# A change to a kernel

A Trainium2 kernel in raw Bass. Each change is traced through the code before it is run; then its result is given, and at the end why.

## The inputs

From the reference program:

~~~python
D_MODEL = 1024
BATCH = 1
SEQ = 2048
DEPTH = 1
DEC_BATCH = 1
DEC_SEQ = 32
PAST_LEN = 512
CHUNK = 64
PAST_CHUNKS = 8
ATT_WINDOW = PAST_CHUNKS * CHUNK
BAND = ATT_WINDOW + CHUNK
MIX_W = D_MODEL
ATT_W = MIX_W // 2
CONV_W = MIX_W - ATT_W
HEAD_DIM = 64
N_HEADS = ATT_W // HEAD_DIM
REL_CLIP = 128
N_REL = 2 * REL_CLIP + 1
CONV_WIDTH = 31
CONV_HIST = CONV_WIDTH - 1
D_FF = -(-8 * D_MODEL // (3 * 256)) * 256
PLE_DIM = 256
IN_COLS = 3 * ATT_W + 2 * CONV_W
EPS = 1e-6
NEG = -1e30
kernel_name = 'hybrid_chunk_attn_conformer_conv_step'
_drawn_inputs = setup_inputs
def setup_inputs(seed: int = 0) -> dict:
    key = jax.random.key(seed)
    ks = jax.random.split(key, 23)
    rows = min(ATT_WINDOW, PAST_LEN)
    def nrm(k, shape, scale):
        return jax.random.normal(k, shape, jnp.float32) * scale
    return {
        'x_prompt': nrm(ks[0], (BATCH, SEQ, D_MODEL), 1.0),
        'x_sample': nrm(ks[1], (DEC_BATCH, DEC_SEQ, D_MODEL), 1.0),
        'p_prompt': nrm(ks[2], (DEPTH, BATCH, SEQ, PLE_DIM), 1.0),
        'p_sample': nrm(ks[3], (DEPTH, DEC_BATCH, DEC_SEQ, PLE_DIM), 1.0),
        'cache_k': nrm(ks[4], (DEPTH, DEC_BATCH, rows, N_HEADS, HEAD_DIM), 1.0),
        'cache_v': nrm(ks[5], (DEPTH, DEC_BATCH, rows, N_HEADS, HEAD_DIM), 0.5),
        'state_conv': nrm(ks[6], (DEPTH, DEC_BATCH, CONV_HIST, CONV_W), 0.5),
        'g_mix': 1.0 + nrm(ks[7], (DEPTH, D_MODEL), 0.02),
        'w_in': nrm(ks[8], (DEPTH, D_MODEL, IN_COLS), D_MODEL ** -0.5),
        'q_gain': 1.0 + nrm(ks[9], (DEPTH, HEAD_DIM), 0.02),
        'k_gain': 1.0 + nrm(ks[10], (DEPTH, HEAD_DIM), 0.02),
        'rel_bias': nrm(ks[11], (DEPTH, N_HEADS, N_REL), 0.1),
        'conv_w': nrm(ks[12], (DEPTH, CONV_WIDTH, CONV_W), CONV_WIDTH ** -0.5),
        'conv_b': nrm(ks[13], (DEPTH, CONV_W), 0.01),
        'conv_ln_g': 1.0 + nrm(ks[14], (DEPTH, CONV_W), 0.02),
        'conv_ln_b': nrm(ks[15], (DEPTH, CONV_W), 0.01),
        'w_out': nrm(ks[16], (DEPTH, MIX_W, D_MODEL), MIX_W ** -0.5),
        'g_ffn': 1.0 + nrm(ks[17], (DEPTH, D_MODEL), 0.02),
        'w_gate_up': nrm(ks[18], (DEPTH, D_MODEL, 2 * D_FF), D_MODEL ** -0.5),
        'w_down': nrm(ks[19], (DEPTH, D_FF, D_MODEL), D_FF ** -0.5),
        'g_ple': 1.0 + nrm(ks[20], (DEPTH, D_MODEL), 0.02),
        'w_ple_gate': nrm(ks[21], (DEPTH, D_MODEL, D_MODEL), D_MODEL ** -0.5),
        'w_ple_proj': nrm(ks[22], (DEPTH, PLE_DIM, D_MODEL), PLE_DIM ** -0.5),
    }
def setup_inputs(seed=0):
    import zlib
    import numpy as np
    out = dict(_drawn_inputs(seed))
    spreads = {}
    factors = {'q_gain': 31.469,
     'rel_bias': 8.0,
     'conv_b': 7.398,
     'conv_ln_g': 6.148,
     'conv_ln_b': 25.997,
     'g_ffn': 4.444,
     'g_ple': 64.0}
    for name, (base, spread) in spreads.items():
        noise = np.random.default_rng([zlib.crc32(name.encode()), seed]).standard_normal(out[name].shape)
        drawn = base * np.exp(spread * noise) if base else spread * noise
        out[name] = __import__('jax').numpy.asarray(drawn.astype(out[name].dtype))
    for name, factor in factors.items():
        out[name] = (out[name] * factor).astype(out[name].dtype)
    return out
~~~

## The kernel

This version passes the check below. Parts that the changes do not touch are left out, as marked.

~~~python
from contextlib import ExitStack
import concourse.bass as bass
from concourse import mybir
F32 = mybir.dt.float32
F32R = mybir.dt.float32r
ACT = mybir.ActivationFunctionType
ALU = mybir.AluOpType
AX = mybir.AxisListType
P = 128
D = 1024
SEQ, DEC = 2048, 32
NT = SEQ + DEC
NB = 5
N = NT // NB
KD = D // P
AW = 512
CT = AW // P
HEADS, HD = 8, 64
CHUNK, PAST = 64, 512
TAPS, HIST = 31, 30
FF = 2816
KF = FF // P
PLE = 256
KP = PLE // P
EPS = 1e-6
NEG = -1e30
TG = 104
NG = N // TG
V_GMIX, V_GFFN, V_GPLE, V_GQ, V_GK, V_CB, V_LG, V_LB, V_CW = 0, 8, 16, 24, 25, 26, 30, 34, 38
NVEC = V_CW + CT * TAPS
GPAD = HIST + SEQ + HIST + DEC
BW = 5 * P
EXT = 767
ORDER = (1, 2, 3, 4, 0)
QKV = 12
def build(nc, t):
    with ExitStack() as ctx:
        def sb(name, shape, dt=F32, until=None):
            return (until or ctx).enter_context(nc.sbuf_tensor(name, shape, dt))
        def dram(name, shape, dt):
            return nc.dram_tensor(name, shape, dt, kind="Internal").ap()
        c = {
            "vec": sb("vec", [P, NVEC]), "ones": sb("ones", [P, P]), "ident": sb("ident", [P, P]),
            "eps": sb("eps", [P, 1]), "gq8": sb("gq8", [P, 1]),
            "y": sb("y", [P, CT, N]),
        }
        s = {
            "qh2": dram("qh2_d", (HEADS * P, NT), F32), "ql2": dram("ql2_d", (HEADS * P, NT), F32),
            "k2": dram("k2_d", (HEADS * P, NT), F32),
            "ck2": dram("ck2_d", (HEADS * P, PAST), F32), "cv2": dram("cv2_d", (PAST, HEADS * P), F32),
            "v2": dram("v2_d", (NT, HEADS * P), F32),
            "uh": dram("uh_d", ((NB - 1) * P, KD * N), F32), "ul": dram("ul_d", ((NB - 1) * P, KD * N), F32),
            "mh": dram("mh_d", (AW, NT), F32), "ml": dram("ml_d", (AW, NT), F32),
            "w_glu": dram("w_glu_lo", (8 * P, D), F32), "w_out": dram("w_out_lo", (D, D), F32), "w_gu": dram("w_gu_lo", (2 * FF, D), F32),
            "w_down": dram("w_down_lo", (D, FF), F32), "w_ple": dram("w_ple_lo", (D, D + PLE), F32),
        }
        c["x_in"] = [ctx.enter_context(nc.semaphore(f"x_in{k}")) for k in range(KD)]
        c["uh"], c["ul"] = (sb(n, [P, KD, N], F32R) for n in ("uh", "ul"))
        c["wres"] = sb("wres", [P, 2 * QKV, KD * P], F32R)
        c["x"], c["z8"] = (sb(n, [P, KD, N]) for n in ("x", "z8"))
        for n in ("mix_in", "first_in", "second_in", "first_split", "hi_done", "lo_done", "used", "cv_mm", "cv_xc",
                  "cv_sq", "cv_sd"):
            c[n] = ctx.enter_context(nc.semaphore(n))
        for n, k in (("w_in", 3), ("low_dma", 4), ("mix_out", 2), ("st_g", 2), ("st_qk", 2)):
            c[n] = [ctx.enter_context(nc.semaphore(f"{n}{q}")) for q in range(k)]
        c["psum"] = ctx.enter_context(nc.psum_tensor("psum", [P, 8, 512], F32))
# ... lines 67 to 73 stand in the diff
            project(nc, t, c, s)
            attend(nc, t, c, s, {"w_in": each, "hi_done": QKV + 8, "lo_done": QKV + 8, "used": NB * QKV + 6})
        GLUS = 8 * (NB - 1)
        finish(nc, t, c, s, {"w_in": each + 16 * GLUS // 2, "hi_done": QKV + 8 + GLUS, "lo_done": QKV + 16,
                             "used": NB * QKV + 8 + GLUS, "low_dma": [16 * GLUS // 2] * 2 + [0] * 2})
def places(c):
    w = c["wres"]
    def at(first, slots, pattern, **sizes):
        return w[:, first:first + slots, :].rearrange("p s e -> p (s e)").rearrange(pattern, **sizes)
    c["pth"] = at(4, 3, "p (a t q) -> p a t q", a=2, t=6)
    ends = at(7, 1, "p (x a q) -> p x a q", x=2, a=2)
    c["ath"], c["atl"] = ends[:, 0, :, :], ends[:, 1, :, :]
    c["k2"] = at(8, 4, "p (h n) -> p h n", h=2)
    c["v2"] = at(12, 4, "p (t h d) -> p t h d", h=2, d=P)
    c["qh2"] = at(16, 2, "p (s h q) -> p s h q", s=4, h=2)
    c["ql2"] = at(18, 2, "p (s h q) -> p s h q", s=4, h=2)
    c["ptl"] = at(20, 3, "p (a t q) -> p a t q", a=2, t=6)
    c["kc"] = at(23, 1, "p (h n) -> p h n", h=2)
    flat, x = w[:, :, :].rearrange("p s e -> p (s e)"), c["x"][:, :, :].rearrange("p k n -> p (k n)")
    half = KF // 2
    def tiles(v, first, count, width):
        return v[:, first:first + count * width].rearrange("p (k n) -> p k n", n=width)
    c["bias0"] = x[:, 2 * KD * P:2 * KD * P + 2 * BW].rearrange("p (h n) -> p h n", h=2)
    c["first_sd"] = x[:, KF * P:KF * P + N]
    c["f_raw"] = [tiles(x, first, half, P) for first in (0, half * P)]
    c["f_hi"] = [tiles(flat, first, half, P) for first in (16384, 19840)]
    c["f_lo"] = [tiles(flat, first, half, P) for first in (18432, 14848, 21248, 22656)]
    c["mh"], c["ml"] = (tiles(flat, first, KD, N) for first in (8192, 11520))
    hl = [*(half * N + f * N for f in range(8)), 17792, 24064]
    c["hh"] = lambda f: flat[:, f * N:(f + 1) * N]
    c["hl"] = lambda f: flat[:, hl[f]:hl[f] + N] if f < len(hl) else c["hl_last"][:, :]
def pair_rows(d, hp, c0, width):
    return d[hp * 2 * P:(hp + 1) * 2 * P, c0:c0 + width].rearrange("(hh p) n -> p hh n", hh=2)
def load_queries(sp, c, s, n):
    hp, g = divmod(n, 9)
    wd = DEC if g == 8 else 2 * P
    for dst, src in ((c["qh2"], s["qh2"]), (c["ql2"], s["ql2"])):
        sp.dma_start(dst[:, n % 4, :, 0:wd].bitcast(F32), pair_rows(src, hp, g * 2 * P, wd)).then_inc(c[f"q_in{n % 4}"], 16)
def biases(sp, t, hp, dst, arrived):
    ext = t["ext"]
    sp.dma_start(dst, bass.AP(ext.tensor, P - 1 + 2 * hp * P * EXT, [[EXT - 1, P], [P * EXT, 2], [1, BW]])).then_inc(arrived, 16)
def mix_load(sp, c, s, b):
    for dst, src in ((c["mh"], "mh"), (c["ml"], "ml")):
        sp.dma_start(dst[:, 0:CT, :].bitcast(F32),
                     s[src].rearrange("(k p) n -> p k n", p=P)[:, :, b * N:(b + 1) * N]).then_inc(c["mix_in"], 16)
def unit_rows(of, u):
    kind, half = u["kind"], KF // 2 * P
    if kind in "XY":
        cols = slice((kind == "Y") * CT * P, ((kind == "Y") + 1) * CT * P)
        return of["w_out"][2 * u["pair"] * P:2 * (u["pair"] + 1) * P, cols].rearrange("(m p) c -> p m c", p=P)
    if kind == "O":
        return of["w_out"][u["m"] * P:(u["m"] + 1) * P, :]
    if kind in "GU":
        r = 2 * (u["half"] * (KF // 2) + u["f"]) + (kind == "U")
        return of["w_gu"][r * P:(r + 1) * P, :]
    if kind == "D":
        return of["w_down"][u["m"] * P:(u["m"] + 1) * P, u["half"] * half:(u["half"] + 1) * half]
    return of["w_ple"][u["m"] * P:(u["m"] + 1) * P, :]
def unit_tiles(place, u, kts):
    if u["kind"] in "XY":
        return place[:, 0:kts, :].rearrange("p (m k) c -> p m (k c)", m=2)
    return place[:, 0:kts, :].rearrange("p k c -> p (k c)")
def load_chunk(sp, c, s, hp, g):
    c0, cols = g * 2 * P, slice(hp * 2 * P, (hp + 1) * 2 * P)
    sp.dma_start(c["k2"][:, :, c0:c0 + 2 * P].bitcast(F32), pair_rows(s["k2"], hp, c0, 2 * P)).then_inc(c[f"kv_in{g}"], 16)
    sp.dma_start(c["v2"][:, 2 * g:2 * g + 2, :, :].rearrange("p t h d -> p t (h d)").bitcast(F32),
                 s["v2"][c0:c0 + 2 * P, cols].rearrange("(t p) d -> p t d", p=P)).then_inc(c[f"kv_in{g}"], 16)
def passes(nc, out, w, u, kts, first, last):
    mm = None
    for n, (kw, ku) in enumerate(kts):
        for j, (wp, up) in enumerate(((0, 0), (0, 1), (1, 0))):
            mm = nc.tensor.matmul(out, w[wp](kw), u[up](ku), start=first and n == 0 and j == 0,
                                  stop=last and n == len(kts) - 1 and j == 2)
    return mm
def twins(d, m, x):
    return d[m * 2 * P:(m + 1) * 2 * P, :].rearrange("(p x) n -> x p n", x=2)[x]
def project(nc, t, c, s):
    QK, V0, NU, NC, NG0 = 8, 8, QKV, 16, 6
    PW = PAST // 2
    with ExitStack() as ctx:
        def sb(name, shape, dt=F32):
            return ctx.enter_context(nc.sbuf_tensor("a_" + name, shape, dt))
        def sem(name):
            return ctx.enter_context(nc.semaphore("a_" + name))
        vec, uh, ul, rstd = c["vec"], c["uh"], c["ul"], c["rstd"]
        pairs = c["wres"][:, :, :].rearrange("p (i x) (k c) -> p i x k c", x=2, c=P)
        w_hi, w_lo = pairs[:, :, 0, :, :], pairs[:, :, 1, :, :]
        room = sb("room", [P, 2, KD * P])
        later = rstd[:, 2:, :].rearrange("p b n -> p (b n)")[:, 0:KD * P]
        w_raw = [e.rearrange("p (k c) -> p k c", c=P) for e in (room[:, 0, :], room[:, 1, :], later)]
        znx = room[:, :, 0:2 * N].rearrange("p s (x n) -> p s x n", x=2).bitcast(F32R)
        x, zqk = c["x"], c["z8"]
        g_raw = x[:, :, :].rearrange("p k n -> p (k n)")[:, 0:3 * KD * P].rearrange("p (s e) -> p s e", s=3)
        first_sq = [zqk[:, 0, :], zqk[:, 1, :], zqk[:, 2, :], zqk[:, 3, :]] + [c["y"][:, e, :] for e in range(CT)]
        ssum = sb("ssum", [P, N])
        zn, zsq = c["y"][:, 0:2, :], c["y"][:, 2, :]
        zsh, zsl = sb("zsh", [P, 2, N], F32R), sb("zsl", [P, N], F32R)
        xsq = [c["y"][:, 3, :], sb("xsq", [P, N])[:, :]]
        r48, r48x = sb("r48", [48, N]), sb("r48x", [P, N], F32R)
        sel, selT = sb("sel", [P, 8, 48], F32R), sb("selT", [P, 8, P], F32R)
        early = zqk[:, 4:8, :].rearrange("p k n -> p (k n)")
        sel_f = early[:, 0:3 * P].rearrange("p (u r) -> p u r", r=48)
        selT_z = early[:, 3 * P:3 * P + 8 * P].rearrange("r (u p) -> r u p", p=P)
        selT_f = selT_z[0:16]
        z = sb("z", [P, 2, N])
        vt = sb("vt", [TG, NG, P])
        v2 = sb("v2", [TG, 2, NG, 4, HD], F32R)
        cr, cc = sb("cr", [P, PW]), sb("cc", [P, 2 * PW], F32R)
        zero = sb("zero", [P, CT, HIST])
        psum = c["psum"]
        ps_rs, ps_ss = psum[:, 0, :], psum[:, 1, :]
        ps_bc, ps_vt, acc = psum[:, 2:4, :], psum[:, 4:6, :], psum[:, 6:8, :]
        vec_in, made, filled, shaped, sel_in = (sem(n) for n in ("vec_in", "made", "filled", "shaped", "sel_in"))
        w_in, w_first, hi_first = c["w_in"], sem("w_first"), sem("hi_first")
        FIRST, REST = slice(0, 2 * P), slice(2 * P, KD * P)
        tanh_out, glu_out = sem("tanh_out"), sem("glu_out")
        sq_first = [sem("sq_first0"), sem("sq_first1")]
        hi_done, lo_done, used, u_read = c["hi_done"], c["lo_done"], c["used"], sem("u_read")
# ... lines 192 to 198 stand in the diff
        st_qk = c["st_qk"]
        st_u = sem("st_u")
        st_v, st_vt = [sem("st_v0"), sem("st_v1")], sem("st_vt")
        cr_in, cr_hi, cr_lo, st_cr = sem("cr_in"), sem("cr_hi"), sem("cr_lo"), sem("st_cr")
        passed = sem("passed")
        def kept(bi):
            return ORDER[bi] >= 3
        def qk_stored(bi, j):
            each = [64 if j % 2 == 0 else 32 if kept(e) else 16 for e in range(NB)]
            return CT * sum(each[:bi]) + (j // 2 + 1) * each[bi] if bi >= 0 else 0
        def vt_stored(bi, m):
            return 16 * (CT * sum(kept(e) for e in range(bi)) + m)
        def piece_at(bi, i):
            return 4 * (bi - 1) + (i - 2) // 2 if bi and i in (2, 4, 6, 8) else None
        units = [(bi, i) for bi in range(NB) for i in range(NU if bi < NB - 1 else NU + NG0)]
        def after(bi, i):
            return (bi, i - NU) if i >= NU else (bi - 1, i)
        def zn_at(bi, i):
            e, d = after(bi, i)
            tiles = [[0, 1], [2], [3, 4], [5], [6], [7]] if e == NB - 1 else [[j] for j in range(QK)]
            return [(e, j) for j in tiles[d]] if e >= 0 and d < len(tiles) else []
        def v_at(bi, i):
            if 10 <= i < NU:
                return (bi, i - 10)
            e, d = after(bi, i)
            return (e, d + 2) if d < 2 and e >= 0 else None
        def squares_at(bi, i):
            if bi + 1 == NB:
                return ()
            if bi == 0:
                return (0, 1, 2) if i == 3 else (i - 1,) if 4 <= i <= 8 else ()
            return ((0, 1, 2), (3, 4), (5, 6), (7,))[i - 3] if 3 <= i <= 6 else ()
        def summed_at(bi):
            return 9 if bi == 0 else 8
        def bank(bi, i):
            return ps_bc[:, i, 0:N] if bi == 0 and i < 2 else acc[:, i % 2, 0:N]
        def stored_at(bi, i):
            if bi + 1 == NB:
                return ()
            if bi == 0:
                return (2 * i - 14, 2 * i - 13) if 7 <= i <= 10 else ()
            return (i - 2,) if 2 <= i <= 9 else ()
        def place(i):
            return i if i < NU else (i - NU + 2) % 4
        block = c["block"]
        @block.sync
        def _(sp):
            def weights(i):
                if i >= 3:
                    sp.wait_ge(lo_done, i - 2)
                sp.dma_start(w_raw[i % 3].rearrange("p k c -> p (k c)"),
                             t["w_in"][i * P:(i + 1) * P, :]).then_inc(w_in[i % 3], 16)
            def store_qk(bi, j):
                b, m, q = ORDER[bi], j // 2, j % 2
                cols = slice(b * N, (b + 1) * N)
                sp.wait_ge(znl_out, bi * QK + j + 1)
                if q == 0:
                    for part, d in enumerate((s["qh2"], s["ql2"])):
                        for x_ in range(2):
                            sp.dma_start(twins(d, m, x_)[:, cols], znx[:, 0, part, :].bitcast(F32)).then_inc(st_qk[0], 16)
                else:
                    sp.dma_start(s["k2"][m * 2 * P:(m + 1) * 2 * P, cols].rearrange("(p x) n -> p x n", x=2),
                                 znx[:, 1, :, :].bitcast(F32)).then_inc(st_qk[1], 16)
                    if kept(bi):
                        sp.dma_start(t["o_k"][m * P:(m + 1) * P, cols], zn[:, 1, :]).then_inc(st_qk[1], 16)
            def store_v(bi, m):
                rows = slice(ORDER[bi] * N, (ORDER[bi] + 1) * N)
                sp.wait_ge(vl_out, bi * CT + m + 1)
                sp.dma_start(s["v2"][rows, m * 2 * P:(m + 1) * 2 * P].rearrange("(g p) d -> p g d", p=TG),
                             v2[:, m % 2, :, :, :].rearrange("p g x d -> p g (x d)").bitcast(F32)).then_inc(st_v[m % 2], 16)
                if kept(bi):
                    sp.wait_ge(v_out, vt_stored(bi, m) // 16 + 1)
                    sp.dma_start(t["o_v"][rows, m * P:(m + 1) * P].rearrange("(g p) d -> p g d", p=TG),
                                 vt[:, :, :]).then_inc(st_vt, 16)
            def store_u(bi, k):
                rows = slice((ORDER[bi] - 1) * P, ORDER[bi] * P)
                for d, u in ((s["uh"], uh), (s["ul"], ul)):
                    sp.dma_start(d[rows, k * N:(k + 1) * N], u[:, k, :].bitcast(F32)).then_inc(st_u, 16)
            def piece_in(e):
                if e:
# ... lines 279 to 295 left out
            def glu_store(m):
                sp.wait_ge(glu_out, m + 1)
                sp.dma_start(t["o_g"][m * P:(m + 1) * P, HIST:HIST + N], zqk[:, 2 * m, :]).then_inc(c["first_g"], 16)
# ... lines 299 to 308 left out
            for bi, i in units:
# ... lines 310 to 351 left out
                if i == NU + 4:
                    sp.wait_ge(lo_done, NU + 7)
                    sp.dma_start(g_raw[:, 0, :], t["w_in"][QKV * P:(QKV + 1) * P, :]).then_inc(w_in[0], 16)
                if i == NU + 3:
                    sp.wait_ge(lo_done, NU + 6)
                    biases(sp, t, 0, c["bias0"], c["bias_in0"])
# ... lines 358 to 368 left out
        def _(act):
# ... lines 370 to 377 left out
            def tanh(m):
                act.wait_ge(z_out, NB * NU + 2 * m + 2)
# ... lines 380 to 397 left out
            def square_z(bi, j):
                act.wait_ge(z_out, bi * NU + j + 1)
                if bi or j >= 2:
                    act.wait_ge(ss_mm, bi * QK + max(j - 1, 0))
                if bi or j:
                    act.wait_ge(zs_lo, bi * QK + j)
                nc.scalar.activation(zsq, zqk[:, j, :], ACT.Square).then_inc(z_sq, 1)
                act.wait_ge(z_sq, bi * QK + j + 1)
                nc.scalar.activation(zsh[:, j % 2, :], zsq, ACT.Copy).then_inc(zs_hi, 1)
# ... lines 407 to 489 left out
        def _(pool):
# ... lines 491 to 524 left out
            for bi in range(NB):
                for j in range(QK):
# ... lines 527 to 531 left out
                    pool.wait_ge(zs_hi, bi * QK + j + 1)
                    pool.wait_ge(ss_mm, bi * QK + j)
                    nc.gpsimd.tensor_tensor(zsl[:, :], zsq, zsh[:, j % 2, :].bitcast(F32),
                                            ALU.subtract).then_inc(zs_lo, 1)
# ... lines 536 to 545 left out
        def _(dve):
# ... lines 547 to 550 left out
            def z_low(j):
                dve.wait_ge(zs_hi, j + 1)
                if j:
                    dve.wait_ge(ss_mm, j)
                nc.vector.tensor_tensor(zsl[:, :], zsq, zsh[:, j % 2, :].bitcast(F32), ALU.subtract).then_inc(zs_lo, 1)
# ... lines 556 to 589 left out
            def evict(bi, i):
# ... lines 591 to 600 left out
                if i >= NU and i % 2 == 0:
                    nc.vector.scalar_tensor_tensor(dst, bank(bi, i), 0.5, rstd[:, bi, :], ALU.mult,
                                                   ALU.mult).then_inc(z_out, 1)
                    return
                nc.vector.tensor_tensor(dst, bank(bi, i), rstd[:, bi, :], ALU.mult).then_inc(z_out, 1)
# ... lines 606 to 652 left out
        def _(pe):
# ... lines 654 to 658 left out
            def sum_z(bi, j):
# ... lines 660 to 663 left out
                pe.wait_ge(zs_lo, bi * QK + j + 1)
# ... lines 665 to 672 left out
            def transposes(bi, m):
                pe.wait_ge(z_out, bi * NU + V0 + m + 1)
# ... lines 675 to 685 left out
            def unit(bi, i):
# ... lines 687 to 690 left out
                if bi or i >= 4:
                    pe.wait_ge(z_out, bi * NU + i - 1)
# ... lines 693 to 751 left out
def attend(nc, t, c, s, base):
# ... lines 753 to 758 left out
    with ExitStack() as ctx:
        def sb(name, shape, dt=F32):
            return ctx.enter_context(nc.sbuf_tensor("b_" + name, shape, dt))
        def sem(name):
            return ctx.enter_context(nc.semaphore("b_" + name))
# ... lines 764 to 782 left out
        psum = c["psum"]
        ps_s, ps_t, ps_o, acc = psum[:, 0:2, :], psum[:, 2:4, :], psum[:, 4:6, :], psum[:, 6:8, :]
        masked = sem("masked")
        bias_in = [c["bias_in0"], sem("bias_in1")]
        q_in = [c[f"q_in{k}"] for k in range(NS)]
        kv_in = [c[f"kv_in{k}"] for k in range(8)]
        cache_in = sem("cache_in")
        qk_done, sc_done, ex_done, rinv_done, tr_done = (sem(n) for n in (
            "qk_done", "sc_done", "ex_done", "rinv_done", "tr_done"))
        pth_done, ptl_done, pv_done = sem("pth_done"), sem("ptl_done"), sem("pv_done")
        rows_out, parts_out, osum_done, att_done, ath_done, atl_done = (sem(n) for n in (
            "rows_out", "parts_out", "osum_done", "att_done", "ath_done", "atl_done"))
        stored = c["mix_out"]
        w_in, hi_done, lo_done, used, u_read = c["w_in"], c["hi_done"], c["lo_done"], c["used"], sem("u_read")
        W0, H0, L0, U0 = base["w_in"], base["hi_done"], base["lo_done"], base["used"]
        low_dma, OWN = c["low_dma"], 10
        u_in = [sem(f"u_in{k}") for k in range(NX)]
        z_out, tanh_out, glu_out = sem("z_out"), sem("tanh_out"), sem("glu_out")
        st_g = c["st_g"]
        gw_in, cv_step = sem("gw_in"), sem("cv_step")
# ... lines 803 to 822 left out
        NK = NV * KD
        AHEAD, TAP0 = KD + KD // 2, 11
        steps = [AHEAD + (NK - AHEAD) * i // NU for i in range(NU + 1)]
        step_at = [max([-1] + [i for i in range(NU) if steps[i] <= e]) for e in range(NK)]
# ... lines 827 to 829 left out
        def reads_done(i):
            bounds = [KD] + steps
# ... lines 832 to 861 left out
        def _(sp):
# ... lines 863 to 870 left out
            def weights(v):
# ... lines 872 to 875 left out
                m = QKV + (v - 2) % 8
# ... lines 877 to 925 left out
            def first_loads(i):
# ... lines 927 to 932 left out
                elif i == 7:
                    for q in range(2):
                        sp.wait_ge(c["st_qk"][q], c["qk_stored"][q])
                    sp.wait_ge(c["first_g"], 16 * (CT - 1))
# ... lines 937 to 995 left out
        def _(dve):
# ... lines 997 to 1045 left out
            def evict(v):
# ... lines 1047 to 1049 left out
                if r == 0:
                    if p >= 2:
                        dve.wait_ge(st_g[p % 2], gates_stored(p - 2))
                    else:
                        dve.wait_ge(c["first_g"], 16 * (CT - 1))
                    nc.vector.scalar_tensor_tensor(z8[:, 2 * (p % 2), :], acc[:, 0, 0:N], 0.5, rs, ALU.mult,
                                                   ALU.mult).then_inc(z_out, 1)
                else:
                    nc.vector.tensor_tensor(z8[:, 2 * (p % 2) + 1, :], acc[:, 1, 0:N], rs, ALU.mult).then_inc(z_out, 1)
# ... lines 1059 to 1068 left out
            def gated(i):
                for v in units_done(i - 2):
                    if v % 2:
                        gate(v // 2)
                    if v + 2 < OWN:
                        weight_low(v + 2)
                for v in units_done(i - 1):
                    evict(v)
# ... lines 1077 to 1098 left out
            for i in range(NU):
# ... lines 1100 to 1111 left out
                gated(i)
                if 0 <= i - TAP0 < CT * TAPS:
                    tap(i - TAP0)
            gated(NU)
# ... lines 1116 to 1126 left out
            for i in range(NU + 1, NU + 3):
                gated(i)
        @block.scalar
        def _(act):
# ... lines 1131 to 1173 left out
            def tanh(p):
                act.wait_ge(z_out, 2 * p + 2)
                b = z8[:, 2 * (p % 2) + 1, :]
                nc.scalar.activation(b, b, ACT.Tanh, scale=0.5).then_inc(tanh_out, 1)
            def gated(i):
                for v in units_done(i - 1):
                    if v + 2 < NV:
                        weight_high(v + 2)
                for v in units_done(i - 2):
                    if v % 2:
                        tanh(v // 2)
            for i in range(2):
                exp(i)
            for i in range(NU):
# ... lines 1188 to 1197 left out
                gated(i)
# ... lines 1199 to 1203 left out
            for i in range(NU, NU + 2):
                gated(i)
# ... lines 1206 to 1209 left out
            for ct in range(CT):
                act.wait_ge(c["cv_xc"], ct + 1)
                nc.scalar.activation(z8[:, 4 + ct, :], y[:, ct, :], ACT.Square).then_inc(c["cv_sq"], 1)
            out_high(NP - 1)
            act.wait_ge(c["cv_mm"], 2)
            nc.scalar.activation(c["first_sd"], acc[:, 1, 0:N], ACT.Sqrt, scale=1.0 / AW,
                                 bias=c["eps"][:, :]).then_inc(c["cv_sd"], 1)
        @block.tensor
        def _(pe):
            def scores(i):
                u = us[i]
                mq, q0, n, g = u["mq"], u["q0"], u["n"], u["g"]
                hh, group = n % 2, n // 2
                sl, hp = group % NS, group // NG8
                if i == unit0[n] and hh == 0:
                    pe.wait_ge(q_in[sl], 32 * (group // NS + 1))
                    if g < 8:
                        pe.wait_ge(kv_in[g], 32 * (hp + 1))
                    else:
                        pe.wait_ge(cache_in, 64 * (hp + 1))
                if i >= 1:
                    pe.wait_ge(sc_done, i)
                half = u["w"] // 2
                at = u["tile0"] * P + g * 2 * PQ - PAST
                if g < 8:
                    runs = [(a, 0, k2[:, hh, at + a * half:at + (a + 1) * half]) for a in range(2)]
                else:
                    runs = [(0, 0, kc[:, hh, 0:half]), (1, 0, kc[:, hh, half:PAST]), (1, PAST - half, kn[:, hh, :])]
                for a, lo, keys in runs:
                    out = ps_s[0:mq, a, lo:lo + keys.shape[-1]]
                    nc.tensor.matmul(out, qh2[:, sl, hh, q0:q0 + mq], keys, start=True, stop=False)
                    mm = nc.tensor.matmul(out, ql2[:, sl, hh, q0:q0 + mq], keys, start=False, stop=True)
                mm.then_inc(qk_done, 1)
            def transposes(i):
                u = us[i]
                mq = u["mq"]
                pe.wait_ge(ex_done, i + 1)
                for part, tiles, steps_ in parts(u):
                    if i >= 1:
                        pe.wait_ge(ptl_done, 2 * i + part - 1)
                    for at, k in enumerate(tiles):
                        wd = u["keys"][k]
                        mm = nc.tensor.transpose(ps_t[0:wd, part, at * P:at * P + mq],
                                                 pr[0:mq, i % 3, k * P:k * P + wd], c["ident"][0:mq, 0:mq])
                    mm.then_inc(tr_done, steps_)
            def values(n, part):
                it = items[n]
                todo = products(it)
                count, q, g = len(todo), n % 2, it["g"]
                if part == 0:
                    if n >= 2:
                        pe.wait_ge(parts_out, 2 * n - 2)
                    if q:
                        pe.wait_ge(rows_out, n // 2 + 1)
                        if n > 1:
                            pe.wait_ge(att_done, n // 2)
                        for p in it["pairs"]:
                            mq, at = p["mq"], 2 * PQ + p["j"] * PQ
                            nc.tensor.transpose(ps_o[:, 1, at:at + mq], rinvs[0:mq, n // 2 % 2, p["j"], :],
                                                c["ident"][0:mq, 0:mq])
                    pe.wait_ge(ptl_done, 2 * (unit0[n] + per[n]))
                for x in range(count * part // per[n], count * (part + 1) // per[n]):
                    a, wd, q0, nq = todo[x]
                    rows = v2[0:wd, 2 * g - 4 + a, q, :] if g < 8 else vc[0:wd, a, q, :]
                    for j, pt in enumerate((pth, ptl)):
                        mm = nc.tensor.matmul(ps_o[:, q, q0:q0 + nq], rows, pt[0:wd, q, a, q0:q0 + nq],
                                              start=x == 0 and j == 0, stop=x == count - 1 and j == 1)
                if part == per[n] - 1:
                    mm.then_inc(pv_done, 1)
            def gated(e):
                v, k = divmod(e, KD)
                w = [lambda k_: w_hi[:, v % 2, k_, :], lambda k_: w_lo[:, v % 2, k_, :]]
                u = [lambda k_: uh[tile_of(v, k_) % NX], lambda k_: ul[tile_of(v, k_) % NX]]
                if k == 0:
                    if v < 2:
                        pe.wait_ge(lo_done, L0)
                    elif v < OWN:
                        pe.wait_ge(lo_done, L0 + v - 1)
                    else:
                        pe.wait_ge(hi_done, H0 + v - 1)
# ... lines 1290 to 1295 stand in the diff
                mm = passes(nc, acc[:, v % 2, 0:N], w, u, [(k, k)], k == 0, k == KD - 1)
                if k == KD - 1:
                    mm.then_inc(used, 1)
                elif v % 8 == 1 and v < NV - 1:
# ... lines 1300 to 1307 stand in the diff
                for e in range(steps[i], steps[i + 1]):
                    gated(e)
                if i + 3 < NU:
                    scores(i + 3)
                if n:
                    j = us[i]["j"]
                    for part in range(per[n - 1] * j // per[n], per[n - 1] * (j + 1) // per[n]):
                        values(n - 1, part)
            pe.wait_ge(cv_step, CT * TAPS)
            pe.wait_ge(z_out, NV - 1)
            for ct in range(CT):
                mm = nc.tensor.matmul(acc[:, 0, 0:N], c["ones"][:, :], y[:, ct, :], start=ct == 0, stop=ct == CT - 1)
            mm.then_inc(c["cv_mm"], 1)
            for part in range(per[NI - 1]):
                values(NI - 1, part)
            pe.wait_ge(c["first_split"], 2)
            pe.wait_ge(c["mix_in"], 32)
            pe.wait_ge(ptl_done, 2 * NU)
            w = [lambda k: c["f_hi"][0][:, k, :], lambda k: c["f_lo"][0][:, k, :]]
            m = [lambda k: c["mh"][:, k, :], lambda k: c["ml"][:, k, :]]
            for e in range(2):
                mm = passes(nc, psum[:, 2 + e, 0:N], w, m, [(CT * e + k, k) for k in range(CT)], True, False)
                if e == 0:
                    pe.wait_ge(z_out, NV)
                    for ct in range(CT):
                        pe.wait_ge(c["cv_sq"], ct + 1)
                        sq = nc.tensor.matmul(acc[:, 1, 0:N], c["ones"][:, :], z8[:, 4 + ct, :], start=ct == 0, stop=ct == CT - 1)
                    sq.then_inc(c["cv_mm"], 1)
            mm.then_inc(used, 1)
def finish(nc, t, c, s, base):
    HF = KF // 2
    KE = KD + KP
    NTAP = CT * TAPS
    def block_units(b):
        us = []
        if b == 0:
            us += [{"kind": "X", "b": 0, "pair": q} for q in range(CT)]
        us += [{"kind": "Y", "b": b, "pair": q} for q in range(CT if b == 0 else 1)]
        us += [{"kind": "O", "b": b, "m": m} for m in range(2, KD) if b]
        for half in range(2):
            for f in range(HF):
                us += [{"kind": k, "b": b, "half": half, "f": f} for k in "GU"]
            us += [{"kind": "D", "b": b, "half": half, "m": m} for m in range(KD)]
        us.append({"kind": "P", "b": b, "m": 0})
        if b + 1 < NB:
            us.append({"kind": "X", "b": b + 1, "pair": 0})
        return us + [{"kind": "P", "b": b, "m": m} for m in range(1, KD)]
    units = [u for b in range(NB) for u in block_units(b)]
    NU = len(units)
    KTS = {"X": KD, "Y": KD, "O": KD, "G": KD, "U": KD, "D": HF, "P": KE}
    at, count, newest, turn = {}, 0, {}, 0
    for v, u in enumerate(units):
        kind = u["kind"]
        u["kts"] = KTS[kind]
        if kind in "XY":
            first = {0: 2, 1: 0, 2: 4, 3: 6}[u["pair"]]
            u["banks"] = [first, first + 1]
        elif kind == "P":
            u["banks"] = [u["m"] % (2 if u["b"] + 1 < NB else 4)]
        else:
            if kind == "O" and u["m"] == 2:
                turn = 0
            u["banks"] = [turn % 4]
            turn += 1
        u["free"] = max([newest.get(k, 0) for k in u["banks"] + ([4 + u["m"] % 2] if kind == "P" else [])])
        u["left0"] = count
        if kind != "X":
            for k in u["banks"]:
                count += 1
                newest[k] = count
        at[kind, u["b"], u.get("half", 0), u.get("m", u.get("f", u.get("pair")))] = v
    def unit_at(kind, b, m, half=0):
        return at[kind, b, half, m]
    split = {v: n for n, v in enumerate(v for v in range(NU) if units[v]["b"] == 0)}
    def first_tile(u):
        return u["kind"] == "G" and u["half"] == u["f"] == 0 or u["kind"] == "P" and u["m"] == 0
    def split_ahead(u):
        return u["b"] == 0 and u["kind"] == "G" and first_tile(u)
    def last_tile(u):
        return u["kind"] == "O" and u["m"] == KD - 1 or u["kind"] == "Y" and u["pair"] == CT - 1
    def low_count(v):
        return base["low_dma"][v % 4] + 16 * (v // 4 + 1)
    with ExitStack() as ctx:
        def sb(name, shape, dt=F32):
            return ctx.enter_context(nc.sbuf_tensor("c_" + name, shape, dt))
        def sem(name):
            return ctx.enter_context(nc.semaphore("c_" + name))
# ... lines 1395 to 1406 left out
        psum = c["psum"]
        acc, ps_c, ps_n = psum, psum[:, 6, :], psum[:, 7, :]
        x_in, mix_in = c["x_in"], c["mix_in"]
        w_in, hi_done, lo_done, used = c["w_in"], c["hi_done"], c["lo_done"], c["used"]
        W0, H0, L0, U0 = base["w_in"], base["hi_done"], base["lo_done"], base["used"]
        low_dma, D0 = c["low_dma"], base["low_dma"]
        p_in, p_hi, p_lo, gw_in = (sem(n) for n in ("p_in", "p_hi", "p_lo", "gw_in"))
        left = sem("left")
        u_hi, u_lo, sq_out, sum_out = (sem(n) for n in ("u_hi", "u_lo", "sq_out", "sum_out"))
        n_mm, n_sd, n_r = sem("n_mm"), sem("n_sd"), sem("n_r")
        sig_out, gs_out, hid_out, hid_hi, hid_lo = (sem(n) for n in (
            "sig_out", "gs_out", "hid_out", "hid_hi", "hid_lo"))
        e_out, y_out = sem("e_out"), sem("y_out")
        stored = [sem("stored0"), sem("stored1")]
        tap, gate_in = sem("tap"), sem("gate_in")
        HALVES = [slice(0, N // 2), slice(N // 2, N)]
        cv_mm, cv_xc, cv_sq, cv_sd = (c["cv_" + n] for n in ("mm", "xc", "sq", "sd"))
        cv_sum, cv_r, cv_xn, cv_aff, cv_sig, cv_out, cv_hi, cv_lo = (sem("cv_" + n) for n in (
# ... lines 1425 to 1950 left out
~~~

## The check

Each version is built for the chip and then run in the instruction-level simulator with its race detector on. The run must end, and the outputs must be finite and agree with the reference within bounds. A version can fail by a data race, a semaphore race, a deadlock, NaN or inf, wrong values, a read of memory that it has not written, or a refusal by the build. The simulator fills memory that was never written with NaN and refuses most reads of bytes that still belong to an earlier tile.

## Change 1, to the kernel above

~~~diff
--- before.py
+++ after.py
@@ -67,7 +67,7 @@
         places(c)
         with ExitStack() as middle:
             c["rstd"] = sb("rstd", [P, NB, N], until=middle)
-            for n in ("q_in0", "q_in1", "q_in2", "q_in3", *(f"kv_in{g}" for g in range(8)), "first_g", "bias_in0"):
+            for n in ("q_in0", "q_in1", "q_in2", "q_in3", *(f"kv_in{g}" for g in range(8)), "first_g", "bias_in0", "first_z"):
                 c[n] = middle.enter_context(nc.semaphore(n))
             each = (QKV // 3 + 3) * 16
             c["block"] = ctx.enter_context(nc.Block())
@@ -192,7 +192,7 @@
         x_first = c["x_in"]
         x_in, x_hi, x_lo, x_sq, x_add = sem("x_in"), sem("x_hi"), sem("x_lo"), sem("x_sq"), sem("x_add")
         rs_mm, rs_sd, rs = sem("rs_mm"), sem("rs_sd"), sem("rs")
-        z_out, z_sq, zs_hi, zs_lo = sem("z_out"), sem("z_sq"), sem("zs_hi"), sem("zs_lo")
+        z_out, z_sq, zs_hi, zs_lo = c["first_z"], sem("z_sq"), sem("zs_hi"), sem("zs_lo")
         ss_mm, ss_sd, ss_r, r_hi, r_lo = sem("ss_mm"), sem("ss_sd"), sem("ss_r"), sem("r_hi"), sem("r_lo")
         bc_mm, zn_out, znh_out, znl_out = sem("bc_mm"), sem("zn_out"), sem("znh_out"), sem("znl_out")
         v_tr, v_out, vh_out, vl_out = sem("v_tr"), sem("v_out"), sem("vh_out"), sem("vl_out")
@@ -1290,6 +1290,8 @@
                         pe.wait_ge(low_dma[v % 2], 16 * (v // 2))
                     if v >= 2:
                         pe.wait_ge(z_out, v - 1)
+                    else:
+                        pe.wait_ge(c["first_z"], NB * QKV + 6)
                 if v % 8 == 2:
                     e_ = tile_of(v, k)
                     pe.wait_ge(u_in[e_ % NX], 32 * ((e_ - KD) // NX + 1))
@@ -1300,8 +1302,8 @@
                     mm.then_inc(u_read, 1)
             for i in range(3):
                 scores(i)
-            for e in range(KD, steps[0]):
-                gated(e)
+                for e in range(KD + i, KD + i + 1 if i < 2 else steps[0]):
+                    gated(e)
             for i in range(NU):
                 n = us[i]["n"]
                 transposes(i)
~~~

### Trace

1. The diff, hunk by hunk.
   - Hunk 1 adds semaphore `first_z` to the `middle` list.
   - Hunk 2 makes `z_out` in `project` be `c["first_z"]` instead of a local `a_z_out`.
   - Hunk 3 adds, in `attend`'s tensor `gated`, an `else` for `v < 2` at `k == 0`: wait `first_z` ≥ `NB * QKV + 6`.
   - Hunk 4 moves the early `gated(e)` calls between `scores(0..2)`. It touches PSUM banks 0, 1 and 7, plus `u_read`.

2. Creation and lifetime. The `middle` loop runs before `project(...)`, so `c["first_z"]` exists when `project` binds it. Both `project` and `attend` run inside `with ExitStack() as middle`, so the semaphore stays held through `attend`, as `first_g` does. `attend` binds a separate `z_out = sem("z_out")`, named `b_z_out`, so its `pe.wait_ge(z_out, v - 1)` keeps its meaning. One more semaphore is live during `attend`; the printed lists stay well under the 256 that the Trainium skill gives.

3. The loop by hand. `AHEAD = KD + KD // 2` = 12, and `steps[0]` = 12. The old code ran e = 8, 9, 10, 11 after `scores(2)`. In the new code i = 0 gives range(8, 9), i = 1 gives range(9, 10), and i = 2 gives range(10, 12). The same four elements run in the same order, with none repeated or dropped. By `divmod(e, 8)` all are v = 1, k = 0..3. The main loop then continues from `steps[0]`.

4. What could the move expose? `gated(8)` opens a group on `acc[:, 1, 0:N]`, bank 7. The last entry of `units` is i = 17, and its `bank(4, 17)` is `acc[:, 1]`, also bank 7, read by the VectorE eviction. Formerly `scores(1)` and `scores(2)` came first, with `pe.wait_ge(sc_done, i)`. Now only `scores(0)` precedes, and it has no `sc_done` wait. The new wait therefore carries this order.

5. Is 66 the right count? `units` holds 4 × 12 + 18 = 66 entries. The printed ends of `evict` each do one `then_inc(z_out, 1)` and the two branches exclude each other. Two consumers agree with one per unit: `unit` waits `bi * NU + i - 1`, which for (4, 17) is 64, and `tanh(2)` waits 60 + 4 + 2 = 66. `NB * QKV + 6` = 60 + 6 = 66. The wait thus requires the eviction of unit 17 itself. An increment attached to an engine instruction fires at its completion, so the VectorE read of bank 7 has ended before the overwrite. The increments printed are all from one engine, and 66 is the final total, so no other subset can meet the wait.

6. Can the wait stall for ever? The eviction of unit 17 needs its matmuls, which sit earlier on the tensor queue in `project`. `gated(8)` also waits `lo_done` ≥ `L0` = `QKV + 8` = 20. That is 18 projected units plus v = 0 and v = 1. `attend`'s `weight_low(v + 2)` begins at v = 2, so those two splits belong to `project`. Neither condition needs `scores(1)` or `scores(2)`, which now sit behind it. The split lines are left out, but the base count says 20 on entry. No cycle appears.

7. Does starting v = 1 sooner break its operands? Its weights are in pair 1: `place(19)` = (19 − 12 + 2) % 4 = 1, equal to `v % 2`, and guarded by the same `lo_done` wait. For block 0 `stored_at` yields nothing at bi = 4, so no store of `uh` competes. The `u_in` wait belongs to `v % 8 == 2` only, so v = 1 reads the resident tiles.

8. Does the earlier `u_read` free anything too soon? Each `u_read` increment is still attached to that k's last matmul, and its order and count are unchanged. A tile's reload can be released earlier, but only after its reads. Matmuls complete in program order, so v = 0's earlier reads are also done.

9. Is interleaving an open group with `scores` harmful? `scores` writes `ps_s`, banks 0 and 1; the group lies in bank 7. A `first_mm` clears the bits of its own bank only, so the partial sum in bank 7 survives. The code for v = 0 is not in the visible loop of `attend`; the change does not alter it.

10. Weighing. The riskiest access is the first matmul of `gated(8)` into bank 7 after only `scores(0)`; `pe.wait_ge(c["first_z"], NB * QKV + 6)` closes it with the exact count. No fault was found in naming, counts, or queue order. The remaining doubt is an omitted line that relied on the old position. The forecast is that the version passes.

Verdict before the run: it passes the check (chance of passing: 90 in 100).

### Result

The version passed the check. It also gave the right result on a Trainium2 chip.

## Why change 1 passed

A near version failed with a data race:

~~~text
PsumBankConflict: PSUM bank conflict (core 0): PE WRITE(psum) and the earlier DVE READ(psum) both use PSUM bank 7, partitions 0-31, and nothing orders them: the earlier instruction is DVE instruction #279 and engine PE is only synchronized with DVE instructions through #275.
Prior Instruction I-2006 : DVE TensorTensor wait:S[used]>=66 out=[dt.float32@z8_set+2080:[[3328, 128], [1, 416]]] in=[dt.float32@psum_set+3584:[[4096, 128], [1, 416]], dt.float32@rstd_set+1664:[[2080, 128], [1, 416]]] op=AluOpType.mult  update:S[a_z_out]++1
[cut]
~~~

From that version to this one:

~~~diff
--- before.py
+++ after.py
@@ -68,5 +68,5 @@
         with ExitStack() as middle:
             c["rstd"] = sb("rstd", [P, NB, N], until=middle)
-            for n in ("q_in0", "q_in1", "q_in2", "q_in3", *(f"kv_in{g}" for g in range(8)), "first_g", "bias_in0"):
+            for n in ("q_in0", "q_in1", "q_in2", "q_in3", *(f"kv_in{g}" for g in range(8)), "first_g", "bias_in0", "first_z"):
                 c[n] = middle.enter_context(nc.semaphore(n))
             each = (QKV // 3 + 3) * 16
@@ -193,5 +193,5 @@
         x_in, x_hi, x_lo, x_sq, x_add = sem("x_in"), sem("x_hi"), sem("x_lo"), sem("x_sq"), sem("x_add")
         rs_mm, rs_sd, rs = sem("rs_mm"), sem("rs_sd"), sem("rs")
-        z_out, z_sq, zs_hi, zs_lo = sem("z_out"), sem("z_sq"), sem("zs_hi"), sem("zs_lo")
+        z_out, z_sq, zs_hi, zs_lo = c["first_z"], sem("z_sq"), sem("zs_hi"), sem("zs_lo")
         ss_mm, ss_sd, ss_r, r_hi, r_lo = sem("ss_mm"), sem("ss_sd"), sem("ss_r"), sem("r_hi"), sem("r_lo")
         bc_mm, zn_out, znh_out, znl_out = sem("bc_mm"), sem("zn_out"), sem("znh_out"), sem("znl_out")
@@ -1291,4 +1291,6 @@
                     if v >= 2:
                         pe.wait_ge(z_out, v - 1)
+                    else:
+                        pe.wait_ge(c["first_z"], NB * QKV + 6)
                 if v % 8 == 2:
                     e_ = tile_of(v, k)
~~~

The easiest place to break was the first matmul of `gated(8)`, where v = 1 begins. It writes `acc[:, v % 2, 0:N]`, PSUM bank 7, and the move puts it after `scores(0)`, which waits on no `sc_done`. Unit (4, 17) of `project` also lies in `acc[:, i % 2, 0:N]` with i = 17, and VectorE reads it in `evict`.

The near version's message names that read and a TensorE write to bank 7, whose own line is cut; that it is the matmul of `gated(8)` follows from the code. The read at `psum_set+3584` is 7 × 512, bank 7; `rstd_set+1664` is 4 × 416, so `bi` = 4; the read waits on `used` at 66. TensorE was synchronized only through DVE #275, short of #279.

The three hunks that differ supply the missing edge. `c["first_z"]` becomes `project`'s `z_out`, and `pe.wait_ge(c["first_z"], NB * QKV + 6)` waits for 60 + 6 = 66, the total of 4 × 12 + 18 evictions, so #279 must have completed. In the kernel before the change `scores(1)` and `scores(2)`, with `pe.wait_ge(sc_done, i)`, stood in front; they likely gave the order, but the producer of `sc_done` is left out.

The rule comes from the message and the Trainium skill's PSUM page: two engines on one bank and quadrant must be ordered by a semaphore. The near version on a chip: not run.

The trace in hindsight. The forecast was right. Steps 4 and 5 decided it: they found the bank 7 overlap with the eviction of unit 17 and counted 66 increments, which the message bears out through `used` at 66 and `bi` = 4. Step 6's claim that the splits for v = 0 and v = 1 belong to `project`, and step 8's that v = 0 ran earlier, rest on left-out lines. The pass settles for the simulator the doubts about deadlock, about operands of v = 1 and about a line relying on the old position; the chip run gave the right result too.

To carry over. When matmuls are moved ahead of instructions whose waits came first on the TensorE queue, find the last reader of the PSUM bank they write on another engine, and check that a remaining wait orders that read before them.
